# A change to a kernel

A Trainium2 kernel in raw Bass. Each change is traced through the code before it is run; then its result is given, and at the end why.

## The inputs

From the reference program:

~~~python
D_MODEL = 1024
BATCH = 1
SEQ = 512
DEPTH = 1
GRID_W = 64
CTX_LEN = 256
RET_HEADS = 4
RET_DK = 128
RET_DV = 128
RET_CHUNK = 128
GLA_HEADS = 4
GLA_DK = 64
GLA_DV = 128
GLA_RANK = 16
GLA_TAU = 16.0
GLA_CHUNK = 64
RET_WIDTH = RET_HEADS * RET_DV
GLA_WIDTH = GLA_HEADS * GLA_DV
D_MIX = RET_WIDTH + GLA_WIDTH
D_FF = 2816
N_MOD = 9
ROPE_BASE = 10000.0
EPS = 1e-6
IN_WIDTHS = (RET_HEADS * RET_DK, RET_HEADS * RET_DK, RET_WIDTH, RET_WIDTH,
             GLA_HEADS * GLA_DK, GLA_HEADS * GLA_DK, GLA_WIDTH, GLA_WIDTH, GLA_RANK, GLA_RANK)
IN_COLS = sum(IN_WIDTHS)
IN_SPLITS = tuple(int(v) for v in np.cumsum(IN_WIDTHS)[:-1])
N_ATTN_HEADS = 8
HEAD_DIM = 64
ATTN_WIDTH = N_ATTN_HEADS * HEAD_DIM
N_RG_BLOCKS = 8
RG_WIDTH = 512
RG_BLOCK = RG_WIDTH // N_RG_BLOCKS
MIX_WIDTH = ATTN_WIDTH + RG_WIDTH
IN_COLS_2 = 3 * ATTN_WIDTH + 2 * RG_WIDTH
DILATED_PATTERNS = ((128, 1), (512, 4), (2048, 16))
BAND_BLOCK = 64
ROPE_THETA = 10000.0
CONV_WIDTH = 4
RG_C = 8.0
def setup_inputs(seed=0):
    out = dict(first_inputs(seed))
    for name, value in second_inputs(seed + 1).items():
        if name != "x":
            out[name + "_2"] = value
    return out
def setup_inputs(seed=0):
    import zlib
    import numpy as np
    out = dict(_drawn_inputs(seed))
    spreads = {}
    factors = {'norm1_w': 5.843,
     'ret_norm_w': 6.61,
     'gla_norm_w': 6.976,
     'norm3_w': 6.271,
     'rg_a_b_2': 8.0,
     'rg_x_b_2': 8.0,
     'norm_cross_g_2': 8.0,
     'norm_mem_g_2': 6.988,
     'norm_mlp_g_2': 5.491}
    for name, (base, spread) in spreads.items():
        noise = np.random.default_rng([zlib.crc32(name.encode()), seed]).standard_normal(out[name].shape)
        drawn = base * np.exp(spread * noise) if base else spread * noise
        out[name] = jnp.asarray(drawn.astype(out[name].dtype))
    for name, factor in factors.items():
        out[name] = (out[name] * factor).astype(out[name].dtype)
    return out
~~~

## The kernel

This version passes the check below. Parts that the changes do not touch are left out, as marked.

~~~python
import math
from contextlib import ExitStack
import numpy as np
import concourse.bass as bass
from concourse import mybir
P = 128
D = 1024
KC = D // P
LAT, CTX = 512, 256
TOK = LAT + CTX
HALF = TOK // 2
DFF = 2816
# ... lines 13 to 15 left out
DFF2 = 4096
NMOD = 9
EPS = 1e-6
RING = 4
# ... lines 20 to 27 stand in the diff
assert sum(L1_SIZES) == FF
L1_UP = [sum(2 * g + 4 for g in L1_SIZES[:n]) for n in range(len(L1_SIZES))]
L1_DOWN = [L1_UP[n] + 2 * g for n, g in enumerate(L1_SIZES)]
PAIR0 = [sum(L1_SIZES[1:n]) for n in range(len(L1_SIZES))]
# ... lines 32 to 53 left out
N_PANELS = P_MLP + 2 * DFF2 // P
# ... lines 55 to 62 left out
N_VEC = _n
# ... lines 64 to 75 left out
DH = 64
# ... lines 77 to 79 left out
SCORE_BANKS = (0, 1, 6, 7)
# ... lines 81 to 86 left out
LR_COLS = 48
LR_ROWS = 112
# ... lines 89 to 95 left out
def build(nc, x_t, ctx_t, cond, ada_t, vecs, panels, lr_w, gate_w, decays, rope_grid, u_tab, level_masks, diag2, ident_h,
          ada_p, cond_t, mem_t, positions, rope_pp_h, window_bias, rg_w, out):
    f32, f32r, bf16, i32 = mybir.dt.float32, mybir.dt.float32r, mybir.dt.bfloat16, mybir.dt.int32
    ACT, ALU, AX = mybir.ActivationFunctionType, mybir.AluOpType, mybir.AxisListType
    ds = bass.ds
    with ExitStack() as stack:
        KB = 1024
        origin = -(-nc.sbuf_base // 64) * 64
        def at(name, cols, offset, dt=f32, rows=P):
            return nc.alloc_sbuf_tensor_at(name, [rows, cols], dt, offset=origin + offset)
        R_RAW, R_HI, R_LO, R_XL, R_XC, R_H, R_G = 0, 16 * KB, 32 * KB, 48 * KB, 64 * KB, 72 * KB, 120 * KB
        R_TMP, R_ADA, R_VEC = 168 * KB, 180 * KB, 202 * KB
        raw = at("raw", RING * PANEL, R_RAW)
        whi = at("whi", RING * PANEL, R_HI, f32r)
        wlo = at("wlo", RING * PANEL, R_LO, f32r)
        x_lat = at("x_lat", KC * LAT, R_XL)
        x_ctx = at("x_ctx", KC * CTX, R_XC)
        h_hi = at("h_hi", KC * TOK, R_H, f32r)
        h_lo = at("h_lo", KC * TOK, R_H + 24 * KB, f32r)
        g_hi = at("g_hi", KC * TOK, R_G, f32r)
        g_lo = at("g_lo", KC * TOK, R_G + 24 * KB, f32r)
        R_MORE = 207 * KB + 896
        g1_hi = at("g1_hi", 4 * TOK, R_G, f32r)
        g1_lo = at("g1_lo", 4 * TOK, R_G + 12 * KB, f32r)
        h32 = [at(f"h32_{kc}", TOK, R_G + (18 + 6 * (kc % 4) + 3 * (kc // 4)) * KB) for kc in range(KC)]
        t_hi = [at(f"t_hi{j}", 3 * HALF, R_G + 24 * KB + j * 4608, f32r) for j in range(4)]
        t_lo_at = [R_G + 42 * KB] + [R_MORE + j * 4608 for j in range(3)]
        t_lo = [at(f"t_lo{j}", 3 * HALF, t_lo_at[j], f32r) for j in range(4)]
        t32 = [at(f"t32_{j}", 3 * HALF, t_lo_at[j]) for j in range(4)]
        t4 = [at(f"t4_{e}", 2 * HALF, R_TMP + (3 + 6 * e) * KB) for e in range(2)]
        up_b = at("up_b", TOK, R_TMP)
        p7s = at("p7s", HALF, R_TMP + 6 * KB)
# ... lines 128 to 146 stand in the diff
        ones_k = at("ones_k", P, R_VEC + 1824)
        lr_raw = at("lr_raw", KC * LR_COLS, R_VEC + 2368)
        gate_sb = [at("gate_sb_f", 256, R_VEC + 3904, rows=LR_ROWS), at("gate_sb_b", 256, R_MORE + 13824, rows=LR_ROWS)]
        ident = at("ident", P, R_VEC + 5440)
        rq = at("rq", HEADS * LAT, R_G)
        rk = at("rk", HEADS * TOK, R_G + 8 * KB)
        rg = at("rg", HEADS * LAT, R_G + 20 * KB)
        gg = at("gg", HEADS * LAT, R_G + 28 * KB)
        gf = at("gf", 2 * TOK, R_G + 36 * KB)
# ... lines 156 to 195 left out
        lsig = at("lsig", 16, R_VEC + 1568)
# ... lines 197 to 231 left out
        rg_h = at("rg_h", 2 * LAT, R_TMP)
        ps = stack.enter_context(nc.psum_tensor("ps", [P, 8 * 512], f32))
        def bank(b, n=512, c0=0):
            return ps[:, b * 512 + c0:b * 512 + c0 + n]
        sems = {}
        def sem(name):
            sems[name] = stack.enter_context(nc.semaphore(name))
            return sems[name]
        raw_ready = [sem(f"raw_ready{s}") for s in range(RING)]
# ... lines 241 to 247 stand in the diff
        condt_loaded, condt_ready, ada_mods = sem("condt_loaded"), sem("condt_ready"), sem("ada_mods")
        act_chain, dve_chain = sem("act_chain"), sem("dve_chain")
        mods_ready = sem("mods_ready")
        silu_done, up_evac, ghi_done, g_ready, down_evac = (sem(n) for n in ("silu_done", "up_evac", "ghi_done", "g_ready", "down_evac"))
        sq_ready, sum_done, stats_ready, root_ready, diag_ready, rstd_ready, xn_ready, hhi_done, h_ready = (
            sem(n) for n in ("sq_ready", "sum_done", "stats_ready", "root_ready", "diag_ready", "rstd_ready", "xn_ready", "hhi_done",
                             "h_ready"))
        out_done = sem("out_done")
        small_loaded = sem("small_loaded")
        mem_loaded, pos_loaded, win2_evac, cs_arg, cs_ready, rope2_done, bias_loaded, rg_loaded, cq_evac = (
            sem(n) for n in ("mem_loaded", "pos_loaded", "win2_evac", "cs_arg", "cs_ready", "rope2_done", "bias_loaded", "rg_loaded", "cq_evac"))
        a_scores, a_max, a_exp, a_prob, a_trans, a_copied, a_values = (
            sem(n) for n in ("a_scores", "a_max", "a_exp", "a_prob", "a_trans", "a_copied", "a_values"))
        rg_conv, rg_gates, rg_sig, rg_la, rg_exp, rg_v, rg_root, rg_hid = (
            sem(n) for n in ("rg_conv", "rg_gates", "rg_sig", "rg_la", "rg_exp", "rg_v", "rg_root", "rg_hid"))
        ls_exp, lsig_ready = sem("ls_exp"), sem("lsig_ready")
        lr_lo_done = sem("lr_lo_done")
        lr_split, lr_pe, lr_act, gate_act, gate_dve = (sem(n) for n in ("lr_split", "lr_pe", "lr_act", "gate_act", "gate_dve"))
        win_evac, rope_loaded, rope_done, u_loaded, masks_loaded = (
            sem(n) for n in ("win_evac", "rope_loaded", "rope_done", "u_loaded", "masks_loaded"))
        decay_made, exp_ready, s_ready, s_evac, pv_done = (sem(n) for n in ("decay_made", "exp_ready", "s_ready", "s_evac", "pv_done"))
        o_ready, o_copied, osq_ready, var_ready, oroot_ready, o_scaled, ohi_done, mix_ready = (
            sem(n) for n in ("o_ready", "o_copied", "osq_ready", "var_ready", "oroot_ready",
                             "o_scaled", "ohi_done", "mix_ready"))
        means_ready, rows_ready = sem("means_ready"), sem("rows_ready")
        mem_squared, mem_summed, mem_stats, mem_root, mem_inverse, mem_hi, mem_ready = (
            sem(n) for n in ("mem_squared", "mem_summed", "mem_stats", "mem_root", "mem_inverse", "mem_hi", "mem_ready"))
        lat_rows, gelu_done = sem("lat_rows"), sem("gelu_done")
        cum_ready, hdiag_ready, spread_ready = sem("cum_ready"), sem("hdiag_ready"), sem("spread_ready")
        rv_copied = sem("rv_copied")
        pair_rows = sem("pair_rows")
        last_ready = sem("last_ready")
        keys_ready = sem("keys_ready")
        h32_done, t_sums, t_rounded, t_ready, t4_rounded, t4_ready = (
            sem(n) for n in ("h32_done", "t_sums", "t_rounded", "t_ready", "t4_rounded", "t4_ready"))
        s_made, s_hi, s_lo, prod_done, seeded, x_silu, b_made, p1_made, g1_rounded, out_half = (
            sem(n) for n in ("s_made", "s_hi", "s_lo", "prod_done", "seeded", "x_silu", "b_made", "p1_made", "g1_rounded", "out_half"))
        qk_copied, v_centred = sem("qk_copied"), sem("v_centred")
        d_ready, x_ready, qk_ready, unit_ready, unit_dve, unit_act, ctx_arg, ctx_exp = (
            sem(n) for n in ("d_ready", "x_ready", "qk_ready", "unit_ready", "unit_dve", "unit_act", "ctx_arg", "ctx_exp"))
# ... lines 288 to 292 left out
        def halves(T):
            return [(0, 0, HALF), (1, HALF, HALF)] if T == TOK else [(0, 0, T)]
# ... lines 295 to 298 left out
        def apart_means():
            return ps[:, :].rearrange("p (t n) -> p t n", n=2 * 512)[:, :, 512:513].rearrange("p t o -> p (t o)")
# ... lines 301 to 308 left out
        def hidden_at(kc, token):
            return kc * TOK + token
        def vcol(name, j=0, n=1):
            return vec[:, VEC_AT[name] + j:VEC_AT[name] + j + n]
# ... lines 313 to 332 left out
        norms = [Norm(0, TOK, (sc(0), sc(1)), (md(0, 0), md(1, 0))),
                 Norm(1, TOK, (sc(2), sc(3)), (md(0, 3), md(1, 3))),
                 Norm(2, LAT, (sc(4),), (md(0, 6),)),
                 Norm(3, LAT, (vc("final_norm_w"),), None, True),
                 Norm(4, LAT, (sc(0),), None),
                 Norm(5, LAT, (vc("norm_cross_g_2"),), None),
# ... lines 339 to 393 left out
        SELF = attention_items(8, aq, ak, av, DH, LAT, 0, 0, 12)
# ... lines 395 to 414 left out
        WIN_BANK = {n: 2 * (first % RING) for n, (_, first, _) in enumerate(WIN)}
# ... lines 416 to 420 left out
        def unit_bank(u, a):
            return 4 * ((u + 1) % 2) + 2 * a
        def scores_of(a):
# ... lines 424 to 447 stand in the diff
                    sp.wait_ge(ada_used, ada_rows(k - ADA_RING + 1))
                sp.dma_start(ada_w[:, j * D:(j + 1) * D], ada_t[k]).then_inc(ada_ready[j], 16)
            def first_panel(p):
                s = p % RING
                if p >= RING:
                    sp.wait_ge(lo_done, p - RING + 1)
                    sp.dma_start(raw[:, s * PANEL:(s + 1) * PANEL], panels[p]).then_inc(raw_ready[s], 16)
# ... lines 455 to 475 left out
            with sp.Fori(P_WIN // RING, N_PANELS // RING) as i:
                for s in range(RING):
                    sp.wait_ge(lo_done, (i - 1) * RING + s + 1)
                    sp.dma_start(raw[:, s * PANEL:(s + 1) * PANEL],
                                 panels[ds(i * RING + s, 1)].rearrange("a p n -> (a p) n")).then_inc(raw_ready[s], 16)
            for kc in range(KC):
                sp.wait_ge(xn_ready, norms[7].xn0 + kc + 1)
                sp.dma_start(out[0, :, kc * LAT:(kc + 1) * LAT], x_lat[:, kc * LAT:(kc + 1) * LAT]).then_inc(out_done, 16)
            sp.wait_ge(out_done, 16 * KC)
        @block.gpsimd
        def _(pool):
            def gla_distances():
                for hp in range(2):
                    pool.wait_ge(cum_ready, hp + 1)
                    pool.wait_ge(panel_done, done(P_WOUT - 1))
                    for u in range(1, TOP + 1):
# ... lines 492 to 497 left out
                        for d in range(2):
                            c = (d if h < P else 2 + d) * LAT
                            src = cum[:, c:c + LAT].rearrange("p (n h) -> p n h", h=2 * h)
# ... lines 501 to 512 left out
            def low_operand(m, j):
# ... lines 514 to 520 left out
                else:
                    ins.then_inc(lo_done, 2)
            low_part(0, 0)
            low_part(1, 1)
            pool.wait_ge(h_ready, KC)
# ... lines 526 to 545 left out
        def _(act):
            chain = [0]
            def link(ins):
                chain[0] += 1
                ins.then_inc(act_chain, 1)
                act.wait_ge(act_chain, chain[0])
            def round_panel(s, turn, p_done=None):
                act.wait_ge(raw_ready[s], turn * 16)
                if p_done is not None:
                    act.wait_ge(panel_done, done(p_done))
                sl = slice(s * PANEL, (s + 1) * PANEL)
                act.activation(whi[:, sl], raw[:, sl], ACT.Copy).then_inc(hi_done, 1)
            def round_ahead(p0, i, c):
                q = p0 + c + 2
# ... lines 560 to 566 stand in the diff
                    act.wait_ge(sum_done, m.n * (KC - 1) + kc - 2)
                buf = act_a[:, 0:TOK] if kc == 0 else squares[kc % 2]
                for xs, n, c0, _ in m.segs():
                    ins = act.activation(buf[:, c0:c0 + n], xs[:, kc * n:(kc + 1) * n], ACT.Square)
                ins.then_inc(sq_ready, 1)
            def scaled_hi(m, kc):
                act.wait_ge(down_evac, x_final(m.n) + kc + 1)
                act.activation(split_of(m)[0][:, kc * LAT:(kc + 1) * LAT], x_lat[:, kc * LAT:(kc + 1) * LAT], ACT.Copy,
                               scale=m.A[0](kc)).then_inc(hhi_done, 1)
            def late_root(m):
                act.wait_ge(stats_ready, m.n + 1)
                act.activation(rms[:, 0:LT], bank(1, LT), ACT.Sqrt, bias=eps_t).then_inc(root_ready, 1)
            def square_both(kc):
# ... lines 580 to 584 left out
                act.activation(scaled, x, ACT.Square, scale=vcol("final_norm_w", kc)).then_inc(sq_ready, 1)
            def memory_squares():
                act.wait_ge(mem_loaded, 16)
                act.activation(mem_sq[:, :], x_ctx[:, :], ACT.Square).then_inc(mem_squared, 1)
            def memory_root():
                act.wait_ge(mem_stats, 1)
                act.activation(mem_rms[:, :], bank(7, 2), ACT.Sqrt, bias=eps_t).then_inc(mem_root, 1)
            def memory_hi():
                for kc in range(KC):
                    act.activation(h_hi[:, KC * LAT + kc * CTX:KC * LAT + (kc + 1) * CTX], x_ctx[:, kc * CTX:(kc + 1) * CTX], ACT.Copy,
                                   scale=vcol("norm_mem_g_2", kc)).then_inc(mem_hi, 1)
            def mix_root():
# ... lines 597 to 600 left out
                act.activation(r_mem[:, :], bank(5, CTX), ACT.Copy).then_inc(lat_rows, 1)
            def norm_parts(m):
                act.wait_ge(stats_ready, m.n + 1)
                act.activation(rms[:, 0:TILES], bank(4, TILES), ACT.Sqrt, bias=eps_t).then_inc(root_ready, 1)
                for j, (_, n, c0, _) in enumerate(m.segs()):
                    for kc in range(KC):
                        act.wait_ge(xn_ready, m.xn0 + j * KC + kc + 1)
                        b = (kc % 2) * TOK + c0
                        act.activation(h_hi[:, m.at(kc, c0):m.at(kc, c0) + n], prod[:, b:b + n], ACT.Identity, bias=m.B[j](kc))\
                            .then_inc(hhi_done, 1)
                    if j == 0:
# ... lines 612 to 630 stand in the diff
                    act.wait_ge(xn_ready, m.xn0 + kc + 1)
                    b = (kc % 2) * TOK
                    for j, (_, n, c0, _) in enumerate(m.segs()):
                        o = h_hi[:, m.at(kc, c0):m.at(kc, c0) + n]
                        if m.B is None:
                            ins = act.activation(o, prod[:, b + c0:b + c0 + n], ACT.Copy)
                        else:
                            ins = act.activation(o, prod[:, b + c0:b + c0 + n], ACT.Identity, bias=m.B[j](kc))
                    ins.then_inc(hhi_done, 1)
                    if m.n == 0:
# ... lines 641 to 648 stand in the diff
                f_per = RING // per_f
                def hidden(i, early=False):
                    for u in range(f_per):
# ... lines 652 to 657 left out
                        if not G["gated"]:
                            act.wait_ge(up_evac, f + 3)
                            act.activation(prod[:, b:b + T], act_a[:, b:b + T], ACT.Square)
                            act.activation(g_hi[:, ds(fo, T)], act_a[:, b:b + T], ACT.Square).then_inc(ghi_done, 1)
# ... lines 662 to 665 left out
                        src, dst = outputs(b0, T), columns_of(act_a, b, T)
                        act.activation(dst, src, ACT.Silu).then_inc(silu_done, 1)
                        act.wait_ge(up_evac, f + 3)
                        act.activation(g_hi[:, ds(fo, T)], prod[:, b:b + T], ACT.Copy).then_inc(ghi_done, 1)
                apart = G["n"] == 0 and G["layer"] == 2
# ... lines 671 to 795 left out
            def head_hi(j):
# ... lines 797 to 799 left out
                src = rg[:, j * LAT:(j + 1) * LAT]
# ... lines 801 to 813 left out
            def gate_unit(n):
# ... lines 815 to 819 left out
                for b in range(2):
                    ins = act.activation(y[:, b * HALF:(b + 1) * HALF], bank(1 + 4 * hp + 2 * b, HALF), ACT.Identity,
                                         bias=vcol(("gla_gate_b_f", "gla_gate_b_b")[d], hp))
# ... lines 823 to 954 left out
            def unit_copy(hp, u):
                for m in (-1,) if u == 2 else (MASKED, TOP - 1, TOP) if u == TOP else ():
# ... lines 957 to 963 left out
                    for a in range(2):
# ... lines 965 to 967 left out
                        elif m == MASKED:
                            c0 = a * TILES * LAT
                            dst = s_gla[:, c0:c0 + LT * (LAT + P)].rearrange("p (t i) -> p t i", t=LT)
                            src = bank(b).rearrange("p (t i) -> p t i", t=LT)
# ... lines 972 to 1065 left out
            def exponential(A, n):
# ... lines 1067 to 1072 left out
                src = row if A is SELF else bank(SCORE_BANKS[n % 4], A["keys"])
# ... lines 1074 to 1120 left out
            def cross_queries():
                for j in range(4):
                    q = P_CQ + j + 2
                    round_panel(q % RING, q // RING + 1, q - RING)
                    if j == 0:
# ... lines 1126 to 1133 stand in the diff
            act.wait_ge(condt_loaded, 16)
# ... lines 1135 to 1140 stand in the diff
            act.wait_ge(cond_loaded, 16)
            act.activation(cond_b[:, :], cond_b[:, :], ACT.Silu).then_inc(cond_ready, 1)
            first_layer()
# ... lines 1144 to 1148 left out
            act.dma_start(x_ctx[:, :], mem_t).then_inc(mem_loaded, 16)
            act.dma_start(pos_i[:, :], positions.partition_broadcast(P)).then_inc(pos_loaded, 16)
# ... lines 1151 to 1183 left out
        def _(dve):
            chain = [0]
            def link(ins):
                chain[0] += 1
                ins.then_inc(dve_chain, 1)
                dve.wait_ge(dve_chain, chain[0])
# ... lines 1190 to 1202 left out
                    link(dve.tensor_tensor(mods[:, c:c + n], mods[:, c:c + n], vcol("ada_b", parts[0] * KC, n), ALU.add))
            def norm_scale(j, row, part, w):
                link(dve.scalar_tensor_tensor(scales[:, j * KC:(j + 1) * KC], mod(row, part), 1.0, vcol(w, 0, KC), ALU.add, ALU.mult))
# ... lines 1206 to 1236 left out
            def scaled_lo(m, kc):
                dve.wait_ge(hhi_done, H_BEFORE[m.n] + kc + 1)
                hi, lo = (a[:, kc * LAT:(kc + 1) * LAT] for a in split_of(m))
                dve.scalar_tensor_tensor(lo, x_lat[:, kc * LAT:(kc + 1) * LAT], m.A[0](kc), hi.bitcast(f32), ALU.mult, ALU.subtract)\
                    .then_inc(h_ready, 1)
            def norm_parts(m):
                token_factors(m)
                dve.wait_ge(rstd_ready, m.spreads + 1)
                for j, (xs, n, c0, _) in enumerate(m.segs()):
                    for kc in range(KC + 1):
# ... lines 1247 to 1250 left out
                        if kc > 0:
# ... lines 1252 to 1256 left out
                            dve.scalar_tensor_tensor(h_lo[:, sl], prod[:, b:b + n], m.B[j](k), h_hi[:, sl].bitcast(f32), ALU.add, ALU.subtract)\
                                .then_inc(h_ready, 1)
                            dve.wait_ge(h_ready, H_BEFORE[m.n] + j * KC + k + 1)
# ... lines 1260 to 1265 left out
            def norm(m):
                if m.n:
                    token_factors(m)
                dve.wait_ge(rstd_ready, m.spreads + 1)
# ... lines 1270 to 1275 stand in the diff
                            o = xs[:, kc * n:(kc + 1) * n] if m.last else prod[:, b + c0:b + c0 + n]
                            ins = dve.scalar_tensor_tensor(o, xs[:, kc * n:(kc + 1) * n], m.A[j](kc), bank(6 + j, n),
                                                           ALU.mult, ALU.mult)
                        ins.then_inc(xn_ready, 1)
                    if kc > 0 and not m.last:
                        k = kc - 1
                        b = (k % 2) * TOK
                        dve.wait_ge(hhi_done, H_BEFORE[m.n] + k + 1)
                        dve.wait_ge(xn_ready, m.xn0 + k + 1)
                        for j, (_, n, c0, _) in enumerate(m.segs()):
                            sl = slice(m.at(k, c0), m.at(k, c0) + n)
                            src = prod[:, b + c0:b + c0 + n]
                            if m.B is None:
                                ins = dve.tensor_tensor(h_lo[:, sl], src, h_hi[:, sl].bitcast(f32), ALU.subtract)
                            else:
                                ins = dve.scalar_tensor_tensor(h_lo[:, sl], src, m.B[j](k), h_hi[:, sl].bitcast(f32),
# ... lines 1292 to 1297 stand in the diff
                dve.wait_ge(mem_squared, 1)
                dve.tensor_reduce(out=mem_sum[:, :], in_=mem_sq[:, :].rearrange("p (k n) -> p n k", k=KC), axis=AX.X, op=ALU.add)\
                    .then_inc(mem_summed, 1)
            def memory_lo():
                for kc in range(KC):
                    dve.wait_ge(mem_hi, kc + 1)
                    sl, src = slice(KC * LAT + kc * CTX, KC * LAT + (kc + 1) * CTX), x_ctx[:, kc * CTX:(kc + 1) * CTX]
                    ins = dve.scalar_tensor_tensor(h_lo[:, sl], src, vcol("norm_mem_g_2", kc), h_hi[:, sl].bitcast(f32), ALU.mult, ALU.subtract)
# ... lines 1306 to 1309 left out
            def final_rows():
                dve.wait_ge(rstd_ready, 5)
                for kc in range(KC):
                    x = x_lat[:, kc * LAT:(kc + 1) * LAT]
                    dve.scalar_tensor_tensor(x, x, vcol("final_norm_w", kc), bank(3), ALU.mult, ALU.mult).then_inc(xn_ready, 1)
            def hidden_up(G):
                T, cols = G["T"], token_cols(G["T"])
                per_f = 2 if G["gated"] else 1
                f_per = RING // per_f
                with dve.Fori(0, G["g"] // f_per) as i:
                    for u in range(f_per):
# ... lines 1321 to 1326 left out
                        if G["gated"]:
                            dve.tensor_tensor(columns_of(prod, b, T), columns_of(act_a, b, T), outputs(4 * u + 2, T), ALU.mult).then_inc(up_evac, 1)
# ... lines 1329 to 1410 left out
                link(dve.tensor_tensor(mods[:, 72 + 24:72 + 40], mods[:, 72 + 24:72 + 40], vcol("ada_b", 24, 16), ALU.add))
# ... lines 1412 to 1483 left out
            def hidden_down(G):
                T = G["T"]
# ... lines 1486 to 1555 left out
            def head_lo(j):
                dve.wait_ge(ohi_done, j + 1)
                sl = slice(j * LAT, (j + 1) * LAT)
                src = rg[:, sl] if j < HEADS else o_pair[j % 2][:, :]
# ... lines 1560 to 1658 left out
            def gla():
# ... lines 1660 to 1680 left out
                def masked(hp, u):
# ... lines 1682 to 1686 left out
                    for a in range(2):
                        c0 = a * TILES * LAT
                        dst = s_gla[:, c0:c0 + LT * (LAT + P)].rearrange("p (t i) -> p t i", t=LT)[:, :, 0:P]
                        src = bank(unit_bank(u, a)).rearrange("p (t i) -> p t i", t=LT)
# ... lines 1691 to 1877 left out
            def rg_scans(c):
# ... lines 1879 to 1889 left out
                sl = slice(c * LAT, (c + 1) * LAT)
                dve.tensor_tensor(ru[:, sl], rg_h[:, 0:LAT], ry[:, sl], ALU.mult).then_inc(rg_hid, 1)
                dve.wait_ge(rg_hid, c + 1)
            def recurrent_lo(c):
                dve.wait_ge(ohi_done, 8 + c + 1)
                sl = slice((4 + c) * LAT, (5 + c) * LAT)
                dve.tensor_tensor(o_lo[:, sl], ru[:, c * LAT:(c + 1) * LAT], o_hi[:, sl].bitcast(f32), ALU.subtract).then_inc(mix_ready, 1)
            dve.sem_inc(up_evac, 2)
# ... lines 1898 to 1917 stand in the diff
            input_projection()
            retention()
            gla()
            residual(P_WOUT, L1_OUTS, 2, norms[2])
            norm(norms[2])
# ... lines 1923 to 1960 left out
        def _(pe):
# ... lines 1962 to 1976 left out
            def first_pair(p0, banks, h_base, cols, at_=h_at, hi=h_hi, lo=h_lo, late=None):
                for c in range(2):
                    pe.wait_ge(lo_done, p0 + c + 1)
                for kc in range(KC):
                    pe.wait_ge(h_ready, h_base + kc + 1)
                    for c in range(2):
                        w = slice(c * PANEL + kc * P, c * PANEL + (kc + 1) * P)
                        for j, (wt, a) in enumerate(((whi, hi), (whi, lo), (wlo, hi))):
                            for b, c0, n in cols:
                                ins = pe.matmul(bank(banks[c] + b, n), wt[:, w], a[:, at_(kc, c0):at_(kc, c0) + n],
                                                start=kc == 0 and j == 0, stop=kc == KC - 1 and j == 2)
                        if kc == KC - 1:
                            ins.then_inc(panel_done, 1)
                    if late is not None and kc == (3 if late.n == 4 else 4):
                        late_stats(late)
            def late_stats(m):
                pe.wait_ge(sum_done, (m.n + 1) * (KC - 1))
                if m.n == 4:
                    for t in range(2 * LT):
                        src = act_a[:, t * P:(t + 1) * P] if t < LT else prod[:, TOK + (t - LT) * P:TOK + (t - LT + 1) * P]
# ... lines 1997 to 2017 left out
            def late_spread(m):
                pe.wait_ge(diag_ready, m.spreads + 1)
                for t in range(LT):
                    ins = spread(bank(3, P, t * P), t)
# ... lines 2022 to 2034 stand in the diff
                    for t in range(LT):
# ... lines 2036 to 2058 stand in the diff
                    if part:
                        pe.wait_ge(lo_done, s + 1)
                    for kc in range(KC):
                        w = slice(s * PANEL + kc * P, s * PANEL + (kc + 1) * P)
                        for j, a in enumerate(acts):
                            for b, c0, n in cols:
                                ins = pe.matmul(bank(2 * s + b, n), wt[:, w], a[:, at_(kc, c0):at_(kc, c0) + n],
                                                start=part == 0 and kc == 0 and j == 0, stop=part == 1 and kc == KC - 1)
                ins.then_inc(panel_done, 1)
            def first_product(m, j):
# ... lines 2069 to 2071 left out
                else:
                    pe.wait_ge(lo_done, p + 2)
# ... lines 2074 to 2109 left out
            def first_down(n):
# ... lines 2111 to 2118 left out
                for d in range(4):
                    pe.wait_ge(lo_done, L1_DOWN[n] + d + 1)
# ... lines 2121 to 2131 left out
                    for e in range(2):
                        for kc in range(g):
                            ins = chunk(d, e, kc)
                        if e == 0:
                            ins.then_inc(out_half, 1)
                        else:
# ... lines 2138 to 2144 stand in the diff
                    if p % 2 == 0:
                        pe.wait_ge(up_evac, p // 2 + 1)
                    panel_product(p % RING, 2 * (p % RING), h_hi, h_lo, cols, at_=hidden_at).then_inc(panel_done, 1)
                first_down(0)
# ... lines 2149 to 2152 left out
            def hidden_up(G, h_base):
                cols = halves(G["T"])
# ... lines 2155 to 2157 left out
                def panel(i, s):
# ... lines 2159 to 2162 left out
                    pe.wait_ge(lo_done, G["p_up"] + i * RING + s + 1)
                    panel_product(s, 2 * s, h_hi, h_lo, cols, at_=at_).then_inc(panel_done, 1)
# ... lines 2165 to 2176 left out
            def hidden_down(G):
                cols = halves(G["T"])
# ... lines 2179 to 2202 left out
            def gate_step(n):
                if n == 2:
                    pe.wait_ge(lr_lo_done, 1)
                    for j, (b, c0, nn) in enumerate(token_cols(TOK)):
                        for kc in range(KC):
                            if j:
                                pe.wait_ge(h_ready, H_BEFORE[1] + KC + kc + 1)
                            both = ((LR_ROWS, h_hi), (LR_COLS, h_lo))
# ... lines 2211 to 2233 left out
            def project(n, b0, last_use):
                kind, first, n_p = WIN[n]
                T = TOK if kind in ("rk", "gk") else LAT
# ... lines 2237 to 2386 left out
            def input_projection2():
# ... lines 2388 to 2391 left out
                for n, (kind, first, n_p) in enumerate(WIN2[2:], 2):
                    cols = token_cols(LAT)
# ... lines 2394 to 2529 left out
            def cross_queries():
                pe.wait_ge(down_evac, x_final(5) + 6)
                first_pair(P_CQ, (0, 2), H_BEFORE[5], token_cols(LAT), hi=c_hi, lo=c_lo, late=norms[5])
                for j in range(2, 4):
                    pe.wait_ge(lo_done, P_CQ + j + 1)
                    panel_product(j, 2 * j, c_hi, c_lo, token_cols(LAT)).then_inc(panel_done, 1)
                pe.wait_ge(cq_evac, 4)
            def cross_output():
                for c in range(RING):
                    pe.wait_ge(lo_done, P_CO + c + 1)
# ... lines 2540 to 2543 left out
            def mixed_part(c, k0, k1):
                if k0 == 0:
                    pe.wait_ge(lo_done, P_WOUT + c + 1)
# ... lines 2547 to 2553 left out
            def residual(p0, o0, a_hi, a_lo, n_k, ready, first=0):
                with pe.Fori(first, KC // RING) as i:
                    for c in range(RING):
                        pe.wait_ge(down_evac, o0 + i * RING + c + RING + 1)
                        pe.wait_ge(lo_done, p0 + i * RING + c + 1)
# ... lines 2559 to 2567 stand in the diff
            retention()
            gla()
            mixed_residual()
            norm(norms[2])
# ... lines 2572 to 2579 left out
            for c in range(1, RING):
                pe.wait_ge(lo_done, P_WOUT2 + c + 1)
# ... lines 2582 to 2613 left out
def window_tables():
# ... lines 2615 to 2619 left out
    bias = np.where(times > 0, np.log(np.maximum(times, 1)) * DH ** 0.5, -1e30)
    bias = bias.reshape(LT, P, LAT).transpose(1, 0, 2).reshape(P, LT * LAT)
    return {"rope_pp_h": pp, "window_bias": bias.astype(np.float32)}
def kernel(**inputs):
# ... lines 2624 to 2630 left out
    vecs = np.zeros((P, N_VEC), np.float32)
# ... lines 2632 to 2636 left out
    panels = np.zeros((N_PANELS, P, PANEL), np.float32)
    at = [0]
# ... lines 2639 to 2672 left out
    for c0 in range(1536, 2048, P):
# ... lines 2674 to 2678 left out
    for c0 in (2304, 2304 + P, 2048, 2048 + P, *range(3072, 3584, P)):
# ... lines 2680 to 2686 left out
    for c0 in range(1536, 2560, P):
        put(w2, 0, KC, c0)
    for c0 in (0, 512):
# ... lines 2690 to 2694 left out
    for c0 in range(0, 512, P):
# ... lines 2696 to 2714 left out
    for z in range(2):
        for g, name in enumerate(("rg_a_w_2", "rg_x_w_2")):
            for n in range(8):
                r = slice(64 * (n % 2), 64 * (n % 2) + 64)
                rg_w[r, z, g, n // 2, r] = a[name][0, z, n]
    cond = np.concatenate([a["c"][0], a["c_ctx"]])
    lr_w, gate_w = np.zeros((P, KC, LR_COLS), np.float32), np.zeros((LR_ROWS, 512), np.float32)
    for d, name in enumerate(("gla_gate_w_f", "gla_gate_w_b")):
# ... lines 2723 to 2729 stand in the diff
        "cond": cond,
        "ada_t": np.ascontiguousarray(a["ada_w"][0].T.reshape(NMOD * KC, P, D)),
        "vecs": vecs,
        "panels": panels,
        "lr_w": lr_w.reshape(P, KC * LR_COLS),
        "gate_w": gate_w,
        "decays": np.concatenate([a["ret_decay_f"][0], a["ret_decay_b"][0]]),
# ... lines 2737 to 2751 left out
~~~

## The check

Each version is built for the chip and then run in the instruction-level simulator with its race detector on. The run must end, and the outputs must be finite and agree with the reference within bounds. A version can fail by a data race, a semaphore race, a deadlock, NaN or inf, wrong values, a read of memory that it has not written, or a refusal by the build. The simulator fills memory that was never written with NaN and refuses most reads of bytes that still belong to an earlier tile. The race detector takes semaphore waits and drains, with what follows from them, as order. Queue order serves between TensorE's matmuls and transposes, except in the row-tile case below; on another engine it does not order a compute instruction's write after an earlier compute instruction's read, whatever the distance. It also counts as data races, when nothing orders them, two engines on one PSUM bank and 32-partition quadrant, reads included; two matmuls from different row tiles of one tiling mode into one bank and quadrant; and two Pool instructions in which different Q7 cores both read or both write the same 16 partitions, the cores being counted from each operand's start partition. A wait on an engine's compute instruction covers its earlier compute instructions. Most reads of SBUF or PSUM bytes last written under another tensor's name are refused, padding included.

## Change 1, to the kernel above

~~~diff
--- before.py
+++ after.py
@@ -20,8 +20,7 @@
 PANEL = KC * P
 ADA_RING = 3
 ADA_PE = 16
-ADA_COLS = ADA_PE * P
-ADA_TILES = ADA_COLS // 512
+ADA_COLS = 2 * P
 ADA_BOTH = 40
 N_FFN = sum(2 * g + KC for g in FF_GROUPS)
 L1_SIZES = (4, 4, 4, 4, 2, 4)
@@ -128,19 +127,20 @@
         s3 = at("s3", 512, R_TMP + 3 * KB)
         act_a = at("act_a", 2 * TOK, R_TMP)
         prod = at("prod", 2 * TOK, R_TMP + 6 * KB)
-        ada_f = [at(f"ada_f{kc}", ADA_COLS, R_H + 8 * kc * KB if kc < 6 else R_G + (24 + 8 * (kc - 6)) * KB) for kc in range(KC)]
-        ada_row = at("ada_row", 512, R_G + 6 * KB)
+        ada_at = (R_MORE, R_H + 6 * KB, R_H + 30 * KB, R_G + 33 * KB, R_H + 15 * KB, R_H + 39 * KB, R_G, R_G + 8 * KB)
+        ada_f = [at(f"ada_f{k}", KC * ADA_COLS, ada_at[k]) for k in range(KC)]
+        ada_row = [at(f"ada_row{b}", ADA_COLS, R_G + (16 + b) * KB) for b in range(2)]
         ada_w = at("ada_w", ADA_RING * D, R_ADA)
         cond_b = at("cond_b", 2 * D, R_ADA + 12 * KB)
-        cond_s = at("cond_s", 2 * KC, R_TMP + 10 * KB)
-        cond_w = at("cond_w", 32 * KC, R_TMP + 10 * KB + 128)
+        cond_s = at("cond_s", 2 * KC, R_ADA + 21 * KB)
+        cond_w = at("cond_w", 32 * KC, R_ADA + 20 * KB)
         ada_prod = at("ada_prod", D, R_ADA + 20 * KB, bf16)
         vec = at("vec", N_VEC, R_VEC)
         mods = at("mods", 2 * NMOD * KC, R_VEC + 800)
         scales = at("scales", 5 * KC, R_VEC + 1408)
         gates = at("gates", 4 * KC, R_VEC + 1664)
-        eps_zero = at("eps_zero", 2, R_VEC + 1792)
-        eps_t, zero_t = eps_zero[:, 0:1], eps_zero[:, 1:2]
+        eps_zero = at("eps_zero", 4, R_VEC + 1792)
+        eps_t, zero_t, row_sel = eps_zero[:, 0:1], eps_zero[:, 1:2], eps_zero[:, 2:4]
         head_rms = at("head_rms", 2 * LT, R_VEC + 2336)
         rms = at("rms", LT + TILES, R_VEC + 5952)
         v_sum = at("v_sum", TILES * HEADS, R_VEC + 4992)
@@ -241,7 +241,9 @@
         hi_done, lo_done, panel_done = sem("hi_done"), sem("lo_done"), sem("panel_done")
         ada_ready = [sem(f"ada_ready{s}") for s in range(ADA_RING)]
         ada_used = sem("ada_used")
-        x_loaded, vec_loaded, cond_loaded, consts = sem("x_loaded"), sem("vec_loaded"), sem("cond_loaded"), sem("consts")
+        x_loaded = [sem("x_loaded0"), sem("x_loaded1")]
+        vec_loaded, cond_loaded, consts = sem("vec_loaded"), sem("cond_loaded"), sem("consts")
+        first_loaded, sel_ready = sem("first_loaded"), sem("sel_ready")
         cond_ready = sem("cond_ready")
         ada_loaded = [sem(f"ada_loaded{kc}") for kc in range(KC)]
         ada_rows_done, ada_copied = sem("ada_rows_done"), sem("ada_copied")
@@ -424,24 +426,23 @@
             return s_gla[:, a * TILES * LAT:(a + 1) * TILES * LAT].rearrange("p (j i) -> p j i", j=TILES)
         @block.sync
         def _(sp):
-            sp.dma_start(x_lat[:, :], x_t).then_inc(x_loaded, 16)
-            sp.dma_start(x_ctx[:, :], ctx_t).then_inc(x_loaded, 16)
-            sp.dma_start(vec[:, :], vecs).then_inc(vec_loaded, 16)
-            sp.dma_start(cond_s[:, :], cond_t).then_inc(condt_loaded, 16)
-            sp.dma_start(lsig[:, 0:8], decays.partition_broadcast(P)).then_inc(small_loaded, 16)
+            for e in range(2):
+                h = slice(e * KC // 2 * LAT, (e + 1) * KC // 2 * LAT)
+                sp.dma_start(x_lat[:, h], x_t[:, h]).then_inc(x_loaded[e], 16)
+                h = slice(e * KC // 2 * CTX, (e + 1) * KC // 2 * CTX)
+                sp.dma_start(x_ctx[:, h], ctx_t[:, h]).then_inc(x_loaded[e], 16)
+            for k in range(KC):
+                sp.dma_start(ada_f[k][:, :], ada_p[k]).then_inc(ada_loaded[k], 16)
+                if k == 1:
+                    for s in range(2):
+                        sp.dma_start(raw[:, s * PANEL:(s + 1) * PANEL], panels[s]).then_inc(raw_ready[s], 16)
+            for s in range(2, RING):
+                sp.dma_start(raw[:, s * PANEL:(s + 1) * PANEL], panels[s]).then_inc(raw_ready[s], 16)
+            sp.dma_start(cond_b[:, :], cond.partition_broadcast(P)).then_inc(cond_loaded, 16)
             sp.dma_start(lr_raw[:, :], lr_w).then_inc(small_loaded, 16)
             for d in range(2):
                 sp.dma_start(gate_sb[d][:, :], gate_w[:, d * 256:(d + 1) * 256]).then_inc(small_loaded, 16)
-            sp.dma_start(ident[:, :], ident_h).then_inc(small_loaded, 16)
             sp.dma_start(rope_pp[:, :], rope_pp_h).then_inc(small_loaded, 16)
-            for kc in range(KC):
-                if kc == KC - 2:
-                    for s in range(2):
-                        sp.dma_start(raw[:, s * PANEL:(s + 1) * PANEL], panels[s]).then_inc(raw_ready[s], 16)
-                sp.dma_start(ada_f[kc][:, :], ada_p[kc]).then_inc(ada_loaded[kc], 16)
-            for s in range(2, RING):
-                sp.dma_start(raw[:, s * PANEL:(s + 1) * PANEL], panels[s]).then_inc(raw_ready[s], 16)
-            sp.dma_start(cond_b[:, :], cond.partition_broadcast(P)).then_inc(cond_loaded, 16)
             def ada_load(k):
                 j = (k - ADA_PE) % ADA_RING
                 if k >= ADA_PE + ADA_RING:
@@ -560,7 +561,7 @@
                 round_panel(q % RING, i + (q // RING + 1), i * RING + (q - RING))
             def square(m, kc):
                 if m.n == 0:
-                    act.wait_ge(x_loaded, 32)
+                    act.wait_ge(x_loaded[kc // (KC // 2)], 32)
                 else:
                     act.wait_ge(down_evac, x_final(m.n) + kc + 1)
                 if kc >= 3:
@@ -612,19 +613,19 @@
                         round_panel((P_WIN + 3) % RING, (P_WIN + 3) // RING + 1, P_WIN - 1)
                         split_gates()
             def split_gates():
-                act.wait_ge(small_loaded, 96)
+                act.wait_ge(small_loaded, 64)
                 raw_parts = lr_raw[:, :].rearrange("p (k c) -> p k c", c=LR_COLS)
                 act.activation(lr_parts[:, :, LR_COLS:64], raw_parts[:, :, 16:32], ACT.Copy)
                 act.activation(lr_parts[:, :, 0:LR_COLS], raw_parts, ACT.Copy).then_inc(lr_split, 1)
             def norm(m):
                 act.wait_ge(stats_ready, m.n + 1)
-                means = apart_means() if m.apart else bank(4, m.T // P)
+                means = apart_means() if m.apart else bank(5, m.T // P, 64)
                 act.activation(rms[:, 0:m.T // P], means, ACT.Sqrt, bias=eps_t).then_inc(root_ready, 1)
                 if m.n == 0:
+                    modulation_row(0)
+                    modulation_row(1)
                     round_panel(0, 1)
                     round_panel(1, 1)
-                    act.wait_ge(ada_rows_done, 1)
-                    act.activation(ada_row[:, :], bank(5), ACT.Copy).then_inc(ada_copied, 1)
                 if m.last:
                     return
                 for kc in range(KC):
@@ -641,8 +642,14 @@
                         for j, (_, n, c0, _) in enumerate(m.segs()):
                             ins = act.activation(h32[kc][:, c0:c0 + n], prod[:, b + c0:b + c0 + n], ACT.Identity, bias=m.B[j](kc))
                         ins.then_inc(h32_done, 1)
-                    if m.n == 0 and kc in (3, 4):
-                        round_panel(kc - 1, 1)
+                    if m.n == 0 and kc + 2 < KC:
+                        modulation_row(kc + 2)
+                if m.n == 0:
+                    round_panel(2, 1)
+                    round_panel(3, 1)
+            def modulation_row(k):
+                act.wait_ge(ada_rows_done, k + 1)
+                act.activation(ada_row[k % 2][:, :], bank(4, ADA_COLS, k % 2 * ADA_COLS), ACT.Copy).then_inc(ada_copied, 1)
             def hidden_up(G):
                 T, cols = G["T"], token_cols(G["T"])
                 per_f = 2 if G["gated"] else 1
@@ -1126,8 +1133,13 @@
                         late_root(norms[5])
                     act.wait_ge(panel_done, done(P_CQ + j))
                     act.activation(aq[:, j * LAT:(j + 1) * LAT], bank(2 * j), ACT.Copy).then_inc(cq_evac, 1)
+            act.dma_start(cond_s[:, :], cond_t).then_inc(condt_loaded, 16)
+            act.dma_start(vec[:, :], vecs).then_inc(vec_loaded, 16)
+            act.dma_start(lsig[:, 0:8], decays.partition_broadcast(P)).then_inc(first_loaded, 16)
+            act.dma_start(ident[:, :], ident_h).then_inc(first_loaded, 16)
+            act.preload_act_table_set("exp_and_others")
             act.wait_ge(vec_loaded, 16)
-            act.wait_ge(small_loaded, 96)
+            act.wait_ge(first_loaded, 32)
             link(act.activation(lsig[:, 8:16], vcol("rg_lambda_2", 0, 8), ACT.Copy))
             link(act.activation(ls_tmp[:, 0:16], lsig[:, :], ACT.Abs))
             act.activation(ls_tmp[:, 0:16], ls_tmp[:, 0:16], ACT.Exp, scale=-1.0).then_inc(ls_exp, 1)
@@ -1135,6 +1147,7 @@
             act.wait_ge(consts, 4)
             act.activation(cond_w[:, :].rearrange("p (k c) -> p k c", c=32)[:, :, 0:2], cond_s[:, :].rearrange("p (k r) -> p k r", r=2),
                            ACT.Silu).then_inc(condt_ready, 1)
+            act.preload_act_table_set("sqrt_and_others")
             for kc in range(KC):
                 square(norms[0], kc)
             norm(norms[0])
@@ -1270,6 +1283,8 @@
                 for kc in range(KC + 1):
                     if kc < KC:
                         b = (kc % 2) * TOK
+                        if m.n == 0:
+                            modulation(kc)
                         if m.n == 0 and kc >= 2:
                             dve.wait_ge(h32_done, kc - 1)
                         for j, (xs, n, c0, _) in enumerate(m.segs()):
@@ -1292,6 +1307,15 @@
                                                                ALU.add, ALU.subtract)
                         ins.then_inc(h_ready, 1)
                         dve.wait_ge(h_ready, H_BEFORE[m.n] + k + 1)
+            def modulation(k):
+                both = mods[:, :].rearrange("p (r m) -> p r m", r=2)
+                bias = vcol("ada_b", 0, 2 * KC)[:, k:k + KC + 1:KC].rearrange("p (o q) -> p o q", o=1).broadcast_to([P, 2, 2])
+                dve.wait_ge(ada_mods, k + 1)
+                dve.tensor_tensor(both[:, :, k:k + KC + 1:KC], bank(5, 4, 4 * k).rearrange("p (q r) -> p r q", r=2), bias, ALU.add)\
+                    .then_inc(mods_ready, 1)
+                dve.wait_ge(mods_ready, k + 1)
+                link(dve.scalar_tensor_tensor(scales[:, 0:2 * KC].rearrange("p (j c) -> p j c", j=2)[:, :, k], both[:, :, KC + k], 1.0,
+                                              vcol("norm1_w", k).broadcast_to([P, 2]), ALU.add, ALU.mult))
             def mix_weights():
                 dve.tensor_tensor(scales[:, 0:KC], vcol("final_norm_w", 0, KC), vcol("norm_mix_g_2", 0, KC), ALU.mult)
             def memory_sums():
@@ -1898,20 +1922,14 @@
             dve.sem_inc(g_ready, 2)
             dve.sem_inc(down_evac, KC)
             dve.wait_ge(vec_loaded, 16)
-            dve.wait_ge(small_loaded, 96)
+            dve.wait_ge(first_loaded, 32)
+            dve.tensor_reduce(out=row_sel, in_=ident[:, :].rearrange("p (j c) -> p c j", c=32)[:, 0:2, :], axis=AX.X, op=ALU.add)\
+                .then_inc(sel_ready, 1)
             log_sigmoids()
             dve.sem_inc(ada_used, 2 * ADA_PE)
             for kc in range(1, KC):
                 add_squares(norms[0], kc)
             token_factors(norms[0])
-            dve.wait_ge(ada_mods, 1)
-            for r in range(2):
-                c = r * NMOD * KC
-                src = bank(4).rearrange("p (q j x) -> p j q x", q=4, j=ADA_TILES)[:, :, :, r]
-                link(dve.tensor_tensor(mods[:, c:c + ADA_PE].rearrange("p (j q) -> p j q", q=4), src,
-                                       vcol("ada_b", 0, ADA_PE).rearrange("p (j q) -> p j q", q=4), ALU.add))
-            norm_scale(0, 0, 1, "norm1_w")
-            norm_scale(1, 1, 1, "norm1_w")
             norm(norms[0])
             first_layer()
             norm_parts(norms[1])
@@ -2022,13 +2040,10 @@
                 ins.then_inc(rstd_ready, 1)
             def spread(out, c):
                 return pe.transpose(out, rms[:, c:c + 1].broadcast_to([P, P]), ident[:, :])
-            def norm(m):
-                if m.n == 0:
-                    pe.wait_ge(consts, 3)
-                    pe.wait_ge(small_loaded, 96)
+            def norm_means(m):
                 pe.wait_ge(sum_done, (m.n + 1) * (KC - 1))
                 for t in range(m.T // P):
-                    out = bank(2 * t + 1, 1) if m.apart else bank(4, 1, t)
+                    out = bank(2 * t + 1, 1) if m.apart else bank(5, 1, 64 + t) if m.n == 0 else bank(4, 1, t)
                     ins = pe.matmul(out, act_a[:, t * P:(t + 1) * P], ones_k[:, 0:1], start=True, stop=not m.apart)
                 if m.apart:
                     pe.wait_ge(sq_ready, (m.n + 1) * KC)
@@ -2036,23 +2051,55 @@
                         ins = pe.matmul(bank(2 * t + 1, 1), squares[(KC - 1) % 2][:, t * P:(t + 1) * P], ones_k[:, 0:1],
                                         start=False, stop=True)
                 ins.then_inc(stats_ready, 1)
+            def norm_spread(m):
                 pe.wait_ge(diag_ready, m.spreads + 1)
                 for t in range(m.T // P):
                     ins = spread(bank(6 + t // LT, P, t % LT * P), t)
                 ins.then_inc(rstd_ready, 1)
-            def first_modulation(k0, k1):
+            def norm(m):
+                norm_means(m)
+                norm_spread(m)
+            def modulation_rows(k):
+                pe.wait_ge(ada_loaded[k], 16)
+                for kc in range(KC):
+                    j = kc % 4
+                    ins = pe.matmul(ps[32 * j:32 * j + 32, 4 * 512 + k % 2 * ADA_COLS:4 * 512 + (k % 2 + 1) * ADA_COLS], cond_w[:, kc * 32:(kc + 1) * 32],
+                                    ada_f[k][:, kc * ADA_COLS:(kc + 1) * ADA_COLS], start=kc < 4, stop=kc >= 4)
+                ins.then_inc(ada_rows_done, 1)
+            def modulation_columns(k):
+                pe.wait_ge(ada_copied, k + 1)
+                if k:
+                    pe.wait_ge(mods_ready, k)
+                for q in range(2):
+                    ins = pe.matmul(bank(5, 2, 4 * k + 2 * q), ada_row[k % 2][:, q * P:(q + 1) * P], row_sel, start=True, stop=True)
+                ins.then_inc(ada_mods, 1)
+            def head():
+                pe.wait_ge(consts, 4)
                 pe.wait_ge(condt_ready, 1)
-                for kc in range(k0, k1):
-                    pe.wait_ge(ada_loaded[kc], 16)
-                    for j in range(ADA_TILES):
-                        ins = pe.matmul(ps[32 * j:32 * j + 32, 5 * 512:6 * 512], cond_w[:, kc * 32:(kc + 1) * 32],
-                                        ada_f[kc][:, j * 512:(j + 1) * 512], start=kc == 0, stop=kc == KC - 1)
-                if k1 == KC:
-                    ins.then_inc(ada_rows_done, 1)
-                    pe.wait_ge(ada_copied, 1)
-                    for q in range(4):
-                        ins = pe.transpose(bank(4, P, q * P), ada_row[:, q * P:(q + 1) * P], ident[:, :])
-                    ins.then_inc(ada_mods, 1)
+                modulation_rows(0)
+                norm_means(norms[0])
+                pe.wait_ge(first_loaded, 32)
+                norm_spread(norms[0])
+                pe.wait_ge(sel_ready, 1)
+                modulation_columns(0)
+                modulation_rows(1)
+                modulation_columns(1)
+                for kc in range(KC):
+                    if kc + 2 < KC:
+                        modulation_rows(kc + 2)
+                    for c in range(2):
+                        if kc == 0:
+                            pe.wait_ge(lo_done, c + 1)
+                        pe.wait_ge(h_ready, kc + 1)
+                        w = slice(c * PANEL + kc * P, c * PANEL + (kc + 1) * P)
+                        for j, (wt, a) in enumerate(((whi, h_hi), (whi, h_lo), (wlo, h_hi))):
+                            for b, c0, n in halves(TOK):
+                                ins = pe.matmul(bank(2 * c + b, n), wt[:, w], a[:, hidden_at(kc, c0):hidden_at(kc, c0) + n],
+                                                start=kc == 0 and j == 0, stop=kc == KC - 1 and j == 2)
+                        if kc == KC - 1:
+                            ins.then_inc(panel_done, 1)
+                        if c == 0 and kc + 2 < KC:
+                            modulation_columns(kc + 2)
             def rounded_first(s, cols, at_):
                 pe.wait_ge(hi_done, s + 1)
                 for part, (wt, acts) in enumerate(((whi, (h_hi, h_lo)), (wlo, (h_hi,)))):
@@ -2138,7 +2185,6 @@
                             ins.then_inc(panel_done, 1)
             def first_layer():
                 cols = halves(TOK)
-                first_pair(0, (0, 2), 0, cols, hidden_at)
                 rounded_first(2, cols, hidden_at)
                 for p in range(3, L1_DOWN[0]):
                     pe.wait_ge(lo_done, p + 1)
@@ -2559,9 +2605,7 @@
                         panel_product(c, 2 * c, a_hi, a_lo, token_cols(LAT), n_k=n_k, ready=ready if c == 0 else None,
                                       at_=merged_at).then_inc(panel_done, 1)
             pe.sem_inc(panel_done, RING)
-            first_modulation(0, KC // 2)
-            norm(norms[0])
-            first_modulation(KC // 2, KC)
+            head()
             first_layer()
             norm(norms[1])
             input_projection()
@@ -2723,7 +2767,8 @@
         lr_w[:, :, 32 * d:32 * d + 16] = w[:, 3584 + 16 * d:3600 + 16 * d].reshape(KC, P, 16).transpose(1, 0, 2)
         for r in (32 * d, 64 + 32 * d):
             gate_w[r:r + 16, 256 * d:256 * d + 256] = a[name][0]
-    ada_p = np.ascontiguousarray(a["ada_w"][0][:, :ADA_COLS].reshape(KC, P, ADA_COLS))
+    ada_p = a["ada_w"][0][:, :ADA_PE * P].reshape(KC, P, 2, KC, P).transpose(3, 1, 0, 2, 4)
+    ada_p = np.ascontiguousarray(ada_p).reshape(KC, P, KC * ADA_COLS)
     arrays = {
         "x_t": feature_major(a["x"][0]),
         "ctx_t": feature_major(a["ctx"][0]),
~~~

### Trace

1. The diff, in order.
- `ADA_COLS` becomes 256; `ADA_TILES` goes.
- `ada_f[k]` stays 8 KiB at new places, `ada_row` becomes two 1 KiB buffers, `cond_w`/`cond_s` move to R_ADA+20/21 KiB, and `eps_zero` grows to 4 columns holding `row_sel`.
- `x_loaded` splits in two; `first_loaded` and `sel_ready` are new.
- SP loads are reordered; four loads move to the ACT queue.
- `square` waits on its half; `split_gates` waits for 64.
- ACT `norm` reads means from bank 5 column 64, and `modulation_row` copies bank 4 halves. Panels 2 and 3 are rounded after the loop. Two table preloads are added.
- DVE gains `modulation(k)` and `row_sel`, and loses the block waiting `ada_mods, 1`.
- PE `norm` splits; `modulation_rows`, `modulation_columns` and `head` replace `first_modulation` and the first `first_pair`.
- The host repacks `ada_p`.

2. Space. `ada_f0` takes R_MORE..+8192; `gate_sb_b` begins at R_MORE+13824. `eps_zero` ends at R_VEC+1808, before `ones_k` at 1824, and `gates` ends at 1792. `cond_w` (1024 B) ends where the 64 B `cond_s` begins, inside `ada_prod`'s 2 KiB; `cond_b` ends at R_ADA+20 KiB. The place of `ls_tmp` is left out.

3. Do the new `ada_f` buffers get overwritten early? In KiB, `h_hi` chunk kc is R_H+3kc, and `h_lo` is R_H+24+3kc.
- `ada_f1` (R_H+6..14) lies under `h_hi` 2..4. ACT writes `h_hi` 2 after `xn_ready` 3, hence after DVE's `ada_mods` 3; PE issued rows(1) before columns(2), and that wait covers it.
- `ada_f2` (R_H+30..38) lies under `h_lo` 2..4, written after `ada_mods` 4.
- `ada_f3` (R_G+33..41) meets h32 of chunks 6 (33..36), 3 (36..39) and 7 (39..42). Chunk 3 comes first, after `ada_mods` 4, which follows rows(3).
- `ada_f4` meets `h_hi` 5..7, after `ada_mods` 6. `ada_f5` meets `h_lo` 5..7, later still.
- `ada_f6`, `ada_f7` and `ada_row` occupy R_G+0..18, below h32[0] at 18. The g1 buffers need finished panels, and `panel_done` is raised at kc=7, after rows(7) and columns(7) at kc=5.

4. `ada_prod` over `cond_w`: the printed DVE order puts `first_layer()` after `norm(norms[0])`, whose modulation(7) waited `ada_mods` 8, past rows(7). No printed write comes earlier.

5. Loads. `first_loaded` gets lsig and ident, 32, and is awaited in full. `small_loaded` gets lr_w, two gate halves and rope_pp, 64. Each `x_loaded[e]` gets two loads, 32; kc 0..3 use half 0 and kc 4..7 half 1. DVE reads of x follow `rstd_ready`, hence all squares. Every printed wait agrees.

6. `row_sel`. Column r sums ident[p, 32j+r] over j, so it is one at p=32j+r. The reduce follows `first_loaded` 32 and PE awaits `sel_ready`. The `eps_zero` initialiser is left out, so its coverage of columns 2..3 is unseen.

7. Do the rows accumulate correctly? Quadrant j receives kc=j with start and kc=j+4 without. The Trainium skill on PSUM says a first matmul clears its whole bank over the written quadrants, here including the other half of bank 4, but that half's groups are closed. Each quadrant's pair is intact and all 128 partitions are written. Outputs start at 32j with K=128, so they are column tiles, not different row tiles. The zero columns of `cond_w` rest on an unseen fill; `act.wait_ge(consts, 4)` remains before the Silu.

8. Values. `transpose(3,1,0,2,4)` yields k, p, kc, q, c, matching `kc*ADA_COLS + q*P`. Column matmuls put (q,r) at 4k+2q+r; DVE reads them as r,q and writes r*72+q*8+k. For k=7 the slice 7:16:8 gives 7 and 15. Scales j=r read part 1 at KC+k. This equals the removed `norm_scale` pair. `tensor_tensor` has one PSUM input, which is legal.

9. Bank 4: can PE write one half while ACT reads the other? rows(1) follows columns(0), which waited `ada_copied` 1. rows(2) follows columns(1), copied 2. rows(3) at kc=1 follows columns(2), copied 3. rows(7) at kc=5 follows columns(6), copied 7. They never coincide. `ada_row[k%2]` is rewritten only after rows(k), which follows columns(k-2).

10. Bank 5. ACT's sqrt precedes modulation_row(0), so `ada_copied` 1 covers it before columns(0) writes. columns(k) waits `mods_ready` k, so DVE's read of k-1 is finished. rounded_first(2) writes banks 4 and 5 after `h_ready` 8, which follows modulation(7) and all eight copies. Banks 6 and 7 are read through xn 7, also earlier.

11. ACT `norm` now uses bank 5 for every norm that is not apart, while PE `norm_means` uses it only for n=0. Does another such norm reach ACT `norm`? norms[1] uses `norm_parts`, which reads bank 4 as PE writes. norms[2] goes through PE `norm`, with LAT's four means, the count `apart_means` supplies; the `apart` definition is left out. Nothing printed shows a mismatch, yet this stays a risk.

12. Is there a cycle? columns(0) and (1) need ACT rows 0 and 1, which precede the rounding of panel 0. At kc=0 PE waits `h_ready` 1; DVE gives it in trip 1, needing `ada_mods` 2, already sent. columns(2) needs ACT copy 3, after `h_hi` 0, with rows(2) issued. kc=1 needs `h_ready` 2, so `ada_mods` 3, sent during kc=0. At kc=5 columns(7) needs copy 8 after `h_hi` 5, and `h_ready` 6 needed only `ada_mods` 7. kc=6 and 7 need `ada_mods` 8, sent at kc=5. Every link points backwards.

13. The rounding of panels 2 and 3 now follows ACT's loop. rounded_first(2) waits `hi_done` 3 and that rounding waits for nothing from it. Slots 2 and 3 are on their first use.

14. `mods_ready` now counts to 8; no other printed use exists, and left-out uses are unknown. DVE's `mods` and `scales` writes touch columns k and k+8, whereas ACT may be reading column k-1: distinct bytes. `modulation` waits `mods_ready` before the scale, and `link` closes that read.

15. Ranking: no certain fault appears in the printed lines. The riskiest access is PE's rows(k+1) in bank 4 against ACT's copy of row k, closed by `pe.wait_ge(ada_copied, k + 1)`. Doubt remains over the apart flags, hidden overlaps and the preload calls. A pass is forecast.

Verdict before the run: it passes the check (chance of passing: 77 in 100).

### Result

The version passed the check. It also gave the right result on a Trainium2 chip.

## Why change 1 passed

A near version failed with a data race:

~~~text
RaceCondition: Single-core race (core 0)
WRITE(prod_86) without proper synchronization with prior op READ(cond_w_100) which is PE instruction #33, but this WRITE is only synchronized with PE instructions through #32.
Prior Instruction I-7495 :  PE Matmult wait:S[ada_loaded2]>=16 out=[dt.float32@ps_set+2048:[[4096, 32], [1, 256]]] in=[dt.float32@ada_f2_89_set:[[2048, 128], [1, 256]], dt.float32@cond_w_100_set:[[256, 128], [1, 32]]] start_tensor_calc=True stop_tensor_calc=False tile_size=(128, 32) tile_position=(0, 0) 
[cut]
~~~

From that version to this one:

~~~diff
--- before.py
+++ after.py
@@ -133,6 +133,6 @@
         ada_w = at("ada_w", ADA_RING * D, R_ADA)
         cond_b = at("cond_b", 2 * D, R_ADA + 12 * KB)
-        cond_s = at("cond_s", 2 * KC, R_TMP + 10 * KB)
-        cond_w = at("cond_w", 32 * KC, R_TMP + 10 * KB + 128)
+        cond_s = at("cond_s", 2 * KC, R_ADA + 21 * KB)
+        cond_w = at("cond_w", 32 * KC, R_ADA + 20 * KB)
         ada_prod = at("ada_prod", D, R_ADA + 20 * KB, bf16)
         vec = at("vec", N_VEC, R_VEC)
~~~

The easiest break is the home of `cond_w`. PE now reads it through `modulation_rows(7)`, inside the normalisation loop, while DVE is already writing `prod`.

In the near version `cond_w` sat at `R_TMP + 10 * KB + 128` for 1024 bytes. The odd half of `prod` spans R_TMP+9 to +12 KiB, so it covers those bytes.

DVE's trip kc=1 waits only for `ada_mods` 2, raised by `modulation_columns(1)`. From the code, PE's order up to there is 8 row matmuls, 6 means, 6 spreads, 2 columns, 8 rows and 2 columns: 32. Number 33 is the first matmul of `modulation_rows(2)`, whose operand is `ada_f2`. This agrees with the message: the write is "only synchronized with PE instructions through #32". The message cuts off the writer; it is likely DVE's `scalar_tensor_tensor` into `prod` at kc=1.

The line `cond_w = at("cond_w", 32 * KC, R_ADA + 20 * KB)` removes the overlap with `prod`. The new bytes lie under `ada_prod`, which the printed DVE order reaches only after `modulation(7)` has waited for `ada_mods` 8, behind every `cond_w` read. The deciding rule comes from the message and the stated check: a write needs a semaphore path from the earlier read on another engine.

The trace in hindsight. The forecast was right. Step 4 decided the matter: it places `ada_prod` over `cond_w` and orders it by `ada_mods` 8. Steps 3 and 12 supply the PE order that the near version's message confirms. Step 15 ranked the bank 4 copy as riskiest; that access is closed as stated, but the near version broke at `cond_w`, whose old overlap with `prod` the trace never named.

Left-out lines carried the `eps_zero` initialiser in step 6, the fill of `cond_w` in step 7 and the apart flags in step 11. The pass settles these for the checker, along with the preload calls. The chip run gave the right result too.

To carry over. When a change interleaves matmuls with a loop that another engine runs, extend the life of every operand they read and compare its byte range with each buffer that loop writes. For each trip, count which PE instruction the writer's wait actually covers.
